# A change to a kernel

A Trainium2 kernel in Tile. Each change is traced through the code before it is run; then its result is given, and at the end why.

## The inputs

From the reference program:

~~~python
D_MODEL = 1024
BATCH = 1
SEQ = 1024
DEPTH = 2
GRID_W = 64
Q_BLOCK = 128
EPS = 1e-6
MIN_FORGET = 1e-20
A_HEADS = 6
A_KV_HEADS = 2
A_GROUP = A_HEADS // A_KV_HEADS
A_HEAD_DIM = 64
A_AXIS_DIM = A_HEAD_DIM // 2
ROPE_THETA = 10000.0
A_WIDTH = A_HEADS * A_HEAD_DIM
A_KV_WIDTH = A_KV_HEADS * A_HEAD_DIM
B_HEADS = 4
B_HEAD_DIM = 48
B_V_DIM = 2 * B_HEAD_DIM
B_QK_WIDTH = B_HEADS * 2 * B_HEAD_DIM
B_WIDTH = B_HEADS * B_V_DIM
C_HEADS = 4
C_KEY_DIM = 64
C_VAL_DIM = 64
C_KEY_WIDTH = C_HEADS * C_KEY_DIM
C_VAL_WIDTH = C_HEADS * C_VAL_DIM
C_CHUNK = 16
D_MIX = A_WIDTH + B_WIDTH + C_VAL_WIDTH
IN_SPLITS = (A_WIDTH, A_KV_WIDTH, A_KV_WIDTH,
             B_QK_WIDTH, B_QK_WIDTH, B_WIDTH,
             C_KEY_WIDTH, C_KEY_WIDTH, C_KEY_WIDTH, C_VAL_WIDTH, C_VAL_WIDTH)
IN_COLS = A_WIDTH + 2 * A_KV_WIDTH + 2 * B_QK_WIDTH + B_WIDTH + 3 * C_KEY_WIDTH + 2 * C_VAL_WIDTH
D_FF = 2816
CONV_W = 3
kernel_name = 'hymba_style_bidir_hybrid_trunk'
def setup_inputs(seed: int = 0) -> dict:
    key = jax.random.key(seed)
    ks = jax.random.split(key, 17)
    f32 = jnp.float32
    def nrm(k, shape, scale):
        return jax.random.normal(k, shape, f32) * scale
    def gain(k, shape):
        return 1.0 + 0.02 * jax.random.normal(k, shape, f32)
    return {
        'x': nrm(ks[0], (BATCH, SEQ, D_MODEL), 1.0),
        'attn_norm': gain(ks[1], (DEPTH, D_MODEL)),
        'w_in': nrm(ks[2], (DEPTH, D_MODEL, IN_COLS), D_MODEL ** -0.5),
        'a_q_norm': gain(ks[3], (DEPTH, A_HEAD_DIM)),
        'a_k_norm': gain(ks[4], (DEPTH, A_HEAD_DIM)),
        'b_q_norm': gain(ks[5], (DEPTH, B_HEAD_DIM)),
        'b_k_norm': gain(ks[6], (DEPTH, B_HEAD_DIM)),
        'b_lambda': nrm(ks[7], (DEPTH, 4, B_HEAD_DIM), 0.1),
        'b_sub_norm': gain(ks[8], (DEPTH, B_WIDTH)),
        'c_lb_logits': nrm(ks[9], (DEPTH, C_KEY_WIDTH), 0.5),
        'c_out_norm': gain(ks[10], (DEPTH, C_VAL_WIDTH)),
        'w_out': nrm(ks[11], (DEPTH, D_MIX, D_MODEL), D_MIX ** -0.5),
        'ffn_norm': gain(ks[12], (DEPTH, D_MODEL)),
        'w_up': nrm(ks[13], (DEPTH, D_MODEL, 2 * D_FF), D_MODEL ** -0.5),
        'conv_w': nrm(ks[14], (DEPTH, CONV_W, D_FF), CONV_W ** -0.5),
        'conv_b': nrm(ks[15], (DEPTH, D_FF), 0.02),
        'w_down': nrm(ks[16], (DEPTH, D_FF, D_MODEL), D_FF ** -0.5),
    }
def setup_inputs(seed=0):
    import zlib
    import numpy as np
    out = dict(_drawn_inputs(seed))
    spreads = {}
    factors = {'a_q_norm': 8.0,
     'a_k_norm': 8.0,
     'b_q_norm': 4.756,
     'b_k_norm': 4.95,
     'b_lambda': 2.768,
     'b_sub_norm': 4.349,
     'c_lb_logits': 3.367,
     'c_out_norm': 6.844,
     'ffn_norm': 2.848,
     'conv_b': 3.957}
    for name, (base, spread) in spreads.items():
        noise = np.random.default_rng([zlib.crc32(name.encode()), seed]).standard_normal(out[name].shape)
        drawn = base * np.exp(spread * noise) if base else spread * noise
        out[name] = __import__('jax').numpy.asarray(drawn.astype(out[name].dtype))
    for name, factor in factors.items():
        out[name] = (out[name] * factor).astype(out[name].dtype)
    return out
~~~

## The kernel

This version passes the check below. Parts that the changes do not touch are left out, as marked.

~~~python
import math
from contextlib import ExitStack
import concourse.bass as bass
import concourse.tile as tile
from concourse import mybir
from concourse._compat import with_exitstack
F32 = mybir.dt.float32
F32R = mybir.dt.float32r
F16 = mybir.dt.float16
U8 = mybir.dt.uint8
AF = mybir.ActivationFunctionType
ALU = mybir.AluOpType
AX = mybir.AxisListType.X
P = 128
D = 1024
T = 1024
KC = D // P
NT = T // P
DEPTH = 2
EPS = 1e-6
MIN_FORGET = 1e-20
D_FF = 2816
NFF = D_FF // P
NGRP = NFF // 2
LEVELS = (1, 2, 4, 8, 16, 32, 64)
A_H, A_KV, A_D = 6, 2, 64
B_H, B_D, B_V = 4, 48, 96
CIN = 256
PP_GA, PP_GF, PP_LB, PP_SUB = 0, 16, 32, 36
PP_CW, PP_CB, PP_N = 44, 44 + 2 * NFF * 3, 44 + 2 * NFF * 4
BR_GQ, BR_GK, BR_BQ, BR_BK, BR_CG, BR_LAM, BR_N = 0, 64, 128, 176, 224, 480, 672
NSLOT = 47
def run_ahead(main, side, ratio):
    due = 0.0
    for _ in main:
        due += ratio
        while due >= 1.0 and side is not None:
            due -= 1.0
            if next(side, False) is False:
                side = None
    if side is not None:
        for _ in side:
            pass
class Trunk:
    def __init__(self, ctx, tc, ins, out):
        self.tc, self.nc, self.i, self.out = tc, tc.nc, ins, out
        nc = tc.nc
        self.cp = ctx.enter_context(tc.tile_pool(name="const", bufs=1))
        self.u = ctx.enter_context(tc.tile_pool(name="u", bufs=NSLOT))
        self.sm = ctx.enter_context(tc.tile_pool(name="sm", bufs=4))
        self.lp = ctx.enter_context(tc.tile_pool(name="lp", bufs=1))
        self.dr = ctx.enter_context(tc.tile_pool(name="dr", bufs=1, space=bass.MemoryType.DRAM))
        self.ps2 = ctx.enter_context(tc.tile_pool(name="ps2", bufs=3, space=bass.MemoryType.PSUM))
        self.ps1 = ctx.enter_context(tc.tile_pool(name="ps1", bufs=2, space=bass.MemoryType.PSUM))
        self.n = 0
        def const(name, shape, dt=F32):
            t = self.cp.tile(shape, dt, name=name, tag=name)
            return t
        self.ident = const("ident", [P, P])
        nc.sync.dma_start(self.ident, ins["c_ident"])
        self.pp = const("pp", [P, PP_N])
        nc.sync.dma_start(self.pp, ins["p_pp"])
        self.identr = const("identr", [P, P], F32R)
        nc.vector.tensor_copy(self.identr, self.ident)
        self.ones = const("ones", [P, P])
        nc.vector.memset(self.ones, 1.0)
        self.mhalf = const("mhalf", [P, 64])
        nc.vector.memset(self.mhalf, -0.5)
        self.toep = const("toep", [P, 1920], F16)
        self.mask = const("mask", [P, 2, len(LEVELS), 64], U8)
        self.late_consts = False
        self.lbp = const("lbp", [P, DEPTH, 4])
    def slot(self, shape, dt=F32, name="u"):
        self.n += 1
        return self.u.tile(shape, dt, name=f"{name}_{self.n}", tag="u")
    def small(self, shape, dt=F32, name="s", bufs=None):
        self.n += 1
        return self.sm.tile(shape, dt, name=f"{name}_{self.n}", tag=name, bufs=bufs)
    def bank2(self, shape, dt=F32):
        self.n += 1
        return self.ps2.tile(shape, dt, name=f"pa_{self.n}", tag="pa")
    def bank1(self, shape, dt=F32):
        self.n += 1
        return self.ps1.tile(shape, dt, name=f"pb_{self.n}", tag="pb")
    def load_late_consts(self):
        nc = self.nc
        m = self.slot([P, 896], name="mtmp")
        nc.sync.dma_start(m, self.i["c_mask"])
        nc.gpsimd.tensor_copy(self.mask.rearrange("p d l t -> p (d l t)"), m)
        for j in range(2):
            w = self.slot([P, 960], name="ttmp")
            nc.sync.dma_start(w, self.i["c_toep"][j])
            nc.gpsimd.tensor_copy(self.toep[:, 960 * j : 960 * j + 960], w)
    def rsqrt(self, out, ss, n, shape):
        nc = self.nc
        nc.vector.tensor_scalar(out, ss, 1.0 / n, EPS, op0=ALU.mult, op1=ALU.add)
        w = 1
        for s in shape:
            w *= s
        e = self.mhalf[:, :w]
        nc.gpsimd.tensor_tensor(out, out, e, op=ALU.pow)
    def lower_bounds(self):
        nc = self.nc
        lg = self.pp[:, PP_LB : PP_LB + 4].rearrange("p (l q) -> p l q", l=2)
        mx = self.small([P, 2], name="lb_m", bufs=1)
        e = self.small([P, 2, 2], name="lb_e", bufs=1)
        s = self.small([P, 2], name="lb_s", bufs=1)
        nc.vector.tensor_tensor(mx, lg[:, 0, :], lg[:, 1, :], op=ALU.max)
        for l in range(2):
# ... lines 110 to 113 left out
        for l in range(2):
            nc.vector.tensor_tensor(e[:, l, :], e[:, l, :], s, op=ALU.mult)
        acc = self.small([P, 2], name="lb_a", bufs=1)
        nc.vector.tensor_copy(acc, e[:, 0, :])
        for l in range(2):
            if l:
                nc.vector.tensor_tensor(acc, acc, e[:, l, :], op=ALU.add)
            nc.vector.tensor_tensor(self.lbp[:, l, 0:2], acc, e[:, 0, :], op=ALU.subtract)
            nc.vector.tensor_scalar(self.lbp[:, l, 0:2], self.lbp[:, l, 0:2], 0.0, None, op0=ALU.max)
            nc.vector.tensor_scalar(self.lbp[:, l, 2:4], self.lbp[:, l, 0:2], -1.0, 1.0, op0=ALU.mult, op1=ALU.add)
    def norm(self, X, goff):
        nc = self.nc
        xh, xl = [], []
        acc = self.slot([P, T], name="ssq")
        for c in range(KC):
            g = self.pp[:, goff + c : goff + c + 1]
            h = self.slot([P, T], F32R, name="xh")
            lo = self.slot([P, T], F32R, name="xl")
            nc.scalar.activation(h, X[c], AF.Copy, scale=g)
            nc.vector.scalar_tensor_tensor(lo, X[c], g, h, op0=ALU.mult, op1=ALU.subtract)
            if c == 0:
# ... lines 135 to 141 left out
        ps = self.bank1([P, NT])
# ... lines 143 to 146 left out
        pb = self.bank2([P, T])
# ... lines 148 to 153 left out
        return xh, xl, r, rbc
    def piece(self, src, shape, hi_eng="act"):
        nc = self.nc
        w = self.slot(shape, name="wraw")
        nc.sync.dma_start(w, src)
        h = self.slot(shape, F32R, name="wh")
        lo = self.slot(shape, F32R, name="wl")
        if hi_eng == "act":
            nc.scalar.activation(h, w, AF.Copy)
        else:
            nc.vector.tensor_copy(h, w)
        nc.vector.tensor_tensor(lo, w, h, op=ALU.subtract)
        return h, lo
    def mm_feature_major(self, ps, wh, wl, xh, xl, ks):
        nc = self.nc
        n = len(ks)
        for j, k in enumerate(ks):
            for w, x, first, last in ((wh(k), xh[k], j == 0, False), (wh(k), xl[k], False, False), (wl(k), xh[k], False, j == n - 1)):
                for hf in range(2):
                    nc.tensor.matmul(ps[:, hf * 512 : hf * 512 + 512], w, x[:, hf * 512 : hf * 512 + 512], start=first, stop=last)
    def mm_token_major(self, ps, t, W, xh, xl, cols):
        nc = self.nc
        ts = slice(t * P, (t + 1) * P)
        for k in range(KC):
            wh, wl = W[k // 2]
            for x, w, first, last in ((xh[k], wh, k == 0, False), (xh[k], wl, False, False), (xl[k], wh, False, k == KC - 1)):
                nc.tensor.matmul(ps, x[:, ts], w[:, k % 2, :cols], start=first, stop=last)
    def weight_plan(self):
        i, plan = self.i, []
        for l in range(DEPTH):
            def group(name, cols):
                for j in range(4):
                    plan.append((i[name][l, j], [P, 2, cols]))
            def blocks(name, js):
                for j in js:
                    plan.append((i[name][l, j], [P, KC, P]))
# ... lines 190 to 205 left out
        self.raws = []
    def prefetch(self, n, raw=1):
        nc = self.nc
        want = min(len(self.plan), self.given + n + raw)
        while len(self.raws) < want:
            src, shape = self.plan[len(self.raws)]
            w = self.slot(shape, name="wraw")
            nc.sync.dma_start(w, src)
            self.raws.append(w)
            split = min(len(self.plan), self.given + n)
            while len(self.ready) < min(split, len(self.raws)):
                self.split_next()
        while len(self.ready) < min(len(self.plan), self.given + n):
            self.split_next()
    def split_next(self):
        nc = self.nc
        j = len(self.ready)
        w, shape = self.raws[j], self.plan[j][1]
        h = self.slot(shape, F32R, name="wh")
        lo = self.slot(shape, F32R, name="wl")
        nc.scalar.activation(h, w, AF.Copy)
        nc.vector.tensor_tensor(lo, w, h, op=ALU.subtract)
        self.ready.append((h, lo))
    def take(self, n=1):
        self.prefetch(n, 0)
        got = self.ready[self.given : self.given + n]
        self.given += n
        return got
    def layer_params(self, l):
        nc = self.nc
        br = self.lp.tile([P, BR_N], F32, name=f"br{l}", tag="br")
        nc.sync.dma_start(br, self.i["p_br"][l])
        self.br = br
        gb = self.lp.tile([P, 2, 2, 4, 48], F32, name=f"gb{l}", tag="gb")
        for pr in range(2):
# ... lines 241 to 246 left out
        self.gb = gb
# ... lines 248 to 250 left out
        lp = self.br[:, BR_LAM : BR_LAM + 192].rearrange("p (a b d) -> p a b d", a=2, b=2)
        pr = self.small([P, 2, 48], name="lam_p", bufs=1)
# ... lines 253 to 255 left out
        nc.vector.tensor_reduce(e, pr, axis=AX, op=ALU.add)
# ... lines 257 to 263 left out
    def proj_cvg(self, xh, xl, r):
        nc = self.nc
        W = self.take(4)
        V = [self.slot([P, NT, P], name="cv") for _ in range(2)]
        G = [self.slot([P, NT, P], name="cg") for _ in range(2)]
        for t2 in range(NT // 2):
            ps = self.bank2([P, 2, 512])
            sg = self.slot([P, 2, 256], name="csig")
            for b in range(2):
                t = 2 * t2 + b
                self.mm_token_major(ps[:, b, :], t, W, xh, xl, 512)
                for p in range(2):
                    nc.scalar.activation(V[p][:, t, :], ps[:, b, p * P : (p + 1) * P], AF.Copy, scale=r[:, t : t + 1])
                nc.scalar.activation(sg[:, b, :], ps[:, b, 256:512], AF.Sigmoid, scale=r[:, t : t + 1])
                for p in range(2):
                    o = 256 + p * P
                    nc.vector.scalar_tensor_tensor(G[p][:, t, :], ps[:, b, o : o + P], r[:, t : t + 1], sg[:, b, p * P : (p + 1) * P], op0=ALU.mult, op1=ALU.mult)
            if t2 >= 1:
                self.prefetch(t2, 1)
        for p in range(2):
            g = self.br[:, BR_CG + p * P : BR_CG + (p + 1) * P].unsqueeze(1).broadcast_to([P, NT, P])
            nc.gpsimd.tensor_tensor(G[p], G[p], g, op=ALU.mult)
        return V, G
    def proj_cz(self, l, p, xh, xl, rbc):
        nc = self.nc
        res = []
        for j in range(3):
            ((wh, wl),) = self.take()
            self.prefetch(1, 1)
            ps = self.bank2([P, T])
            self.mm_feature_major(ps, lambda k: wh[:, k, :], lambda k: wl[:, k, :], xh, xl, range(KC))
            z = self.slot([P, T], name="cz")
            nc.vector.tensor_tensor(z, ps, rbc, op=ALU.mult)
            if j == 0:
                s = self.slot([P, T], name="csg")
                nc.scalar.activation(s, z, AF.Sigmoid)
                nc.gpsimd.tensor_tensor(z, z, s, op=ALU.mult)
            else:
                nc.scalar.activation(z, z, AF.Sigmoid)
                nc.vector.tensor_scalar(z, z, self.lbp[:, l, 2 + p : 3 + p], self.lbp[:, l, p : p + 1], op0=ALU.mult, op1=ALU.add)
                nc.vector.tensor_scalar(z, z, MIN_FORGET, None, op0=ALU.max)
            res.append(z)
            yield
        self.cz = res
    def proj_a(self, xh, xl, r, tab):
        nc = self.nc
        W = self.take(4)
        out = []
        cgq, sgq, cgk, sgk = tab
        for t2 in range(NT // 2):
            ps = self.bank2([P, 2, 8, A_D])
            sq = self.slot([P, 2, 8, A_D], name="asq")
            for b in range(2):
                t = 2 * t2 + b
                self.mm_token_major(ps[:, b, :, :], t, W, xh, xl, 512)
                nc.scalar.activation(sq[:, b, :, :], ps[:, b, :, :], AF.Square, scale=r[:, t : t + 1])
                yield
            ss = self.small([P, 2, 8], name="ass")
            nc.vector.tensor_reduce(ss, sq, axis=AX, op=ALU.add)
            self.rsqrt(ss.rearrange("p b h -> p (b h)"), ss.rearrange("p b h -> p (b h)"), A_D, [16])
            nc.vector.tensor_tensor(ss, ss, r[:, 2 * t2 : 2 * t2 + 2].unsqueeze(2).broadcast_to([P, 2, 8]), op=ALU.mult)
            q = self.slot([P, 2, 8, A_D], name="aqk")
            s3 = sq
            nc.vector.tensor_tensor(q, ps, ss.unsqueeze(3).broadcast_to([P, 2, 8, A_D]), op=ALU.mult)
            tt = slice(2 * t2, 2 * t2 + 2)
            for hs, n, cg, sg in ((slice(0, 6), 6, cgq, sgq), (slice(6, 8), 2, cgk, sgk)):
                for b in range(2):
                    t = 2 * t2 + b
                    c_ = cg[:, t, :].unsqueeze(1).broadcast_to([P, n, A_D])
                    s_ = sg[:, t, :].unsqueeze(1).broadcast_to([P, n, A_D])
                    nc.gpsimd.tensor_tensor(s3[:, b, hs, :], q[:, b, hs, :], s_, op=ALU.mult)
                    nc.vector.tensor_tensor(q[:, b, hs, :], q[:, b, hs, :], c_, op=ALU.mult)
            nc.vector.tensor_tensor(q[:, :, :, 0:32], q[:, :, :, 0:32], s3[:, :, :, 32:64], op=ALU.add)
            nc.vector.tensor_tensor(q[:, :, :, 32:64], q[:, :, :, 32:64], s3[:, :, :, 0:32], op=ALU.add)
            out.append(q)
            self.prefetch(t2, 1)
        self.aqk = out
    def rope_tables(self, l):
        nc = self.nc
        cs = self.slot([P, 2, NT, A_D], name="rope")
        nc.sync.dma_start(cs, self.i["c_rope"])
        tq = self.slot([P, 2, NT, A_D], name="ropeq")
        tk = self.slot([P, 2, NT, A_D], name="ropek")
        for t, off, f in ((tq, BR_GQ, A_D**-0.5), (tk, BR_GK, 1.0)):
            g = self.br[:, off : off + A_D].unsqueeze(1).broadcast_to([P, NT, A_D])
            for j in range(2):
                nc.gpsimd.tensor_tensor(t[:, j], cs[:, j], g, op=ALU.mult)
            if f != 1.0:
                nc.gpsimd.tensor_scalar(t, t, f, 1.0, op0=ALU.mult, op1=ALU.mult)
        return tq[:, 0], tq[:, 1], tk[:, 0], tk[:, 1]
    def proj_b(self, pr, xh, xl, r):
        nc = self.nc
        W = self.take(4)
        out = []
        for t2 in range(NT // 2):
            ps = self.bank2([P, 2, 512])
            v = ps[:, :, :384].rearrange("p b (s d) -> p b s d", d=B_D)
            sq = self.slot([P, 2, 8, B_D], name="bsq")
            for b in range(2):
                t = 2 * t2 + b
                self.mm_token_major(ps[:, b, :384], t, W, xh, xl, 384)
                nc.scalar.activation(sq[:, b, :, :], v[:, b, :, :], AF.Square, scale=r[:, t : t + 1])
                yield
            ss = self.small([P, 2, 8], name="bss")
            nc.vector.tensor_reduce(ss, sq, axis=AX, op=ALU.add)
            self.rsqrt(ss.rearrange("p b h -> p (b h)"), ss.rearrange("p b h -> p (b h)"), B_D, [16])
            nc.vector.tensor_tensor(ss, ss, r[:, 2 * t2 : 2 * t2 + 2].unsqueeze(2).broadcast_to([P, 2, 8]), op=ALU.mult)
            q = self.slot([P, 2, 8, B_D], name="bqk")
            nc.vector.tensor_tensor(q, v, ss.unsqueeze(3).broadcast_to([P, 2, 8, B_D]), op=ALU.mult)
            g = self.gb[:, pr].rearrange("p j s d -> p (j s d)").unsqueeze(1).broadcast_to([P, 2, 384])
            qf = q.rearrange("p b s d -> p b (s d)")
            nc.gpsimd.tensor_tensor(qf, qf, g, op=ALU.mult)
            out.append(q)
            self.prefetch(t2, 1)
        self.bqk[pr] = out
    def proj_v(self, xh, xl, r):
        nc = self.nc
        W = self.take(4)
        self.v = []
        for t2 in range(NT // 2):
            ps = self.bank2([P, 2, 512])
            for b in range(2):
                t = 2 * t2 + b
                self.mm_token_major(ps[:, b, :], t, W, xh, xl, 512)
                v = self.slot([P, T], F32R, name="v")
                av = v[:, 0:256].rearrange("p (g s d) -> p g s d", g=2, s=2)
                pa = ps[:, b, 0:128].rearrange("p (g d) -> p g d", g=2)
                rt = r[:, t : t + 1]
                nc.scalar.activation(av[:, :, 0, :], pa, AF.Copy, scale=rt)
                nc.scalar.activation(v[:, 256:640], ps[:, b, 128:512], AF.Copy, scale=rt)
                nc.vector.scalar_tensor_tensor(av[:, :, 1, :], pa, rt, av[:, :, 0, :], op0=ALU.mult, op1=ALU.subtract)
                nc.vector.scalar_tensor_tensor(v[:, 640:1024], ps[:, b, 128:512], rt, v[:, 256:640], op0=ALU.mult, op1=ALU.subtract)
                self.v.append(v)
                yield
    def recurrence(self, p, V, G):
        nc = self.nc
        q, ff, fb = self.cz
        F = (ff, fb)
        KX, QP, TT = [], [], []
        for d in range(2):
            k = self.slot([P, T], name="kx")
            nc.vector.tensor_scalar(k, F[d], -1.0, 1.0, op0=ALU.mult, op1=ALU.add)
            KX.append(k)
        ks = self.slot([P, T], name="ksum")
        nc.gpsimd.tensor_tensor(ks, KX[0], KX[1], op=ALU.add)
        for d in range(2):
            x = self.slot([P, T], name="qp")
            nc.vector.tensor_tensor(x, q, F[d], op=ALU.mult)
            QP.append(x)
            TT.append(self.slot([P, T], name="tt"))
        yield
        A = []
        for hd in range(2):
            rows = slice(hd * 64, hd * 64 + 64)
            ps = self.bank2([P, NT, P])
            for c in range(NT):
                cs = slice(c * P, (c + 1) * P)
                nc.tensor.matmul(ps[:, c, :], ks[rows, cs], q[rows, cs], start=True, stop=True)
            a = self.slot([P, T], name="ca")
            nc.scalar.activation(a, ps.rearrange("p c t -> p (c t)"), AF.Copy)
            A.append(a)
            yield
        cur = [F[0], F[1]]
        off = 0
        for li, h in enumerate(LEVELS):
            nb = 64 // h
            for d in range(2):
                side = 1 - d
                qv = QP[d].rearrange("p (n w h) -> p n w h", w=2, h=h)
                for hd in range(2):
                    rows = slice(hd * 64, hd * 64 + 64)
                    ps = self.bank1([P, NT, nb, h])
                    for c in range(NT):
                        nc.tensor.matmul(
                            ps[:, c, :, :],
                            KX[d][rows, c * P : (c + 1) * P],
                            qv[rows, c * nb : (c + 1) * nb, side, :],
                            start=True,
                            stop=True,
                        )
                    av = A[hd].rearrange("p (c n w h) -> p c n w h", c=NT, w=2, h=h)[:, :, :, side, :]
                    m = self.mask[:, d, li, :].rearrange("p (n h) -> p n h", h=h).unsqueeze(1).broadcast_to([P, NT, nb, h])
                    nc.vector.copy_predicated(av, m, ps)
                    yield
                kv = KX[d].rearrange("p (n w h) -> p n w h", w=2, h=h)
                tv = cur[d].rearrange("p (n w) -> p n w", w=2)
                nn = T // (2 * h)
                bc = [tv[:, :, w].unsqueeze(2).broadcast_to([P, nn, h]) for w in range(2)]
                nc.vector.tensor_tensor(kv[:, :, d, :], kv[:, :, d, :], bc[1 - d], op=ALU.mult)
                nc.gpsimd.tensor_tensor(qv[:, :, 1 - d, :], qv[:, :, 1 - d, :], bc[d], op=ALU.mult)
                nx = TT[d][:, off : off + nn]
                nc.vector.tensor_tensor(nx, tv[:, :, 0], tv[:, :, 1], op=ALU.mult)
                cur[d] = nx
                yield
            off += T // (2 * h)
        KT = []
        for d in range(2):
            kt = self.slot([P, NT, P], name="kt")
            for c4 in range(2):
                ps = self.bank1([P, 4, P])
                for j in range(4):
                    c = 4 * c4 + j
                    nc.tensor.transpose(ps[:, j, :], KX[d][:, c * P : (c + 1) * P], self.ident)
                nc.scalar.activation(kt[:, 4 * c4 : 4 * c4 + 4, :], ps, AF.Copy)
            KT.append(kt)
            yield
        S = self.slot([P, 2, NT, 64], name="cs")
        for d in range(2):
            ps = self.bank1([P, NT, 64])
            order = list(range(NT - 1)) if d == 0 else list(range(NT - 1, 0, -1))
            for c in order:
                for hd in range(2):
                    rows = slice(hd * 64, hd * 64 + 64)
                    nc.tensor.matmul(ps[rows, c, :], KT[d][:, c, rows], V[:, c, rows], start=True, stop=True)
            for j, c in enumerate(order):
                to = c + 1 if d == 0 else c - 1
                if j == 0:
                    nc.vector.tensor_copy(S[:, d, to, :], ps[:, c, :])
                else:
                    nc.vector.scalar_tensor_tensor(S[:, d, to, :], S[:, d, c, :], cur[d][:, c : c + 1], ps[:, c, :], op0=ALU.mult, op1=ALU.add)
            yield
        ps = self.bank2([P, 2, NT, 64])
        for c in range(NT):
            cs = slice(c * P, (c + 1) * P)
            for hd in range(2):
                rows = slice(hd * 64, hd * 64 + 64)
                terms = [(A[hd][:, cs], V[:, c, rows])]
                if c > 0:
                    terms.append((QP[0][rows, cs], S[rows, 0, c, :]))
                if c < NT - 1:
                    terms.append((QP[1][rows, cs], S[rows, 1, c, :]))
                for j, (a, b) in enumerate(terms):
                    nc.tensor.matmul(ps[:, hd, c, :], a, b, start=j == 0, stop=j == len(terms) - 1)
            if c % 2:
                yield
        sq = self.slot([P, 2, NT, 64], name="csq")
        nc.scalar.activation(sq, ps, AF.Square)
        ss = self.small([P, 2, NT], name="css")
        nc.vector.tensor_reduce(ss, sq, axis=AX, op=ALU.add)
        sf = ss.rearrange("p h c -> p (h c)")
        self.rsqrt(sf, sf, 64, [16])
        o = self.slot([P, NT, 2, 64], name="co")
        nc.vector.tensor_tensor(o.rearrange("p c h v -> p h c v"), ps, ss.unsqueeze(3).broadcast_to([P, 2, NT, 64]), op=ALU.mult)
        of = o.rearrange("p c h v -> p c (h v)")
        nc.gpsimd.tensor_tensor(of, of, G, op=ALU.mult)
        yield
        pt = self.bank2([P, NT, P])
        for c in range(NT):
            nc.tensor.transpose(pt[:, c, :], of[:, c, :], self.ident)
        O = self.slot([P, T], name="oc")
        nc.scalar.activation(O, pt.rearrange("p c t -> p (c t)"), AF.Copy)
        self.O[6 + p] = O
        yield
    def stack(self, srcs, rows):
        nc = self.nc
        ps = self.bank2([P, NT, P], F32R)
        for t in range(NT):
            nc.tensor.transpose(ps[:rows, t, :], srcs[t], self.identr)
        o = self.slot([P, T], F32R, name="stk")
        nc.scalar.activation(o[:rows, :], ps[:rows].rearrange("p c t -> p (c t)"), AF.Copy)
        return o
    def split(self, out, src, n, w, dup):
        nc = self.nc
        if dup:
            src = src.unsqueeze(2).broadcast_to([P, n, 2, w])
            hi, lo = out[:, :, 0:2, :], out[:, :, 2:4, :]
        else:
            hi, lo = out[:, :, 0, :], out[:, :, 1, :]
        nc.scalar.activation(hi, src, AF.Copy)
        nc.vector.tensor_tensor(lo, src, hi, op=ALU.subtract)
    def prep_a(self):
        sq, sk = [], []
        for t in range(NT):
            src = self.aqk[t // 2][:, t % 2]
            s = self.slot([P, 6, 2, A_D], F32R, name="asq")
            self.split(s, src[:, 0:6, :], 6, A_D, False)
            sq.append(s)
            if t % 2 == 0:
                k = self.slot([P, 2, 2, 4, A_D], F32R, name="ask")
            self.split(k[:, t % 2], src[:, 6:8, :], 2, A_D, True)
            sk.append(k[:, t % 2])
        flat = lambda v: v.rearrange("p a d -> p (a d)")
        self.akk, self.aq = [], []
        for g in range(A_KV):
            self.akk.append([self.stack([flat(s[:, g, 2 * w : 2 * w + 2, :]) for s in sk], 2 * A_D) for w in range(2)])
            for h in range(3):
                self.aq.append(self.stack([flat(s[:, 3 * g + h]) for s in sq], 2 * A_D))
    def prep_b(self, h):
        src = self.bqk[h // 2]
        j = 4 * (h % 2)
        sq, sk = [], []
        for t in range(NT):
            v = src[t // 2][:, t % 2]
            if t % 4 == 0:
                q = self.slot([P, 4, 2, 2, B_D], F32R, name="bsq")
            if t % 2 == 0:
                k = self.slot([P, 2, 2, 4, B_D], F32R, name="bsk")
            self.split(q[:, t % 4], v[:, j : j + 2, :], 2, B_D, False)
            self.split(k[:, t % 2], v[:, j + 2 : j + 4, :], 2, B_D, True)
            sq.append(q[:, t % 4])
            sk.append(k[:, t % 2])
        flat = lambda v: v.rearrange("p a d -> p (a d)")
        q = [self.stack([flat(s[:, i]) for s in sq], 2 * B_D) for i in range(2)]
        k = [[self.stack([flat(s[:, i, 2 * w : 2 * w + 2, :]) for s in sk], 2 * B_D) for w in range(2)] for i in range(2)]
        return q, k
    def scores(self, q, kk, rows, t):
        nc = self.nc
        ps = self.bank2([P, T])
        for hf in range(2):
            hs = slice(hf * 512, hf * 512 + 512)
            for w in range(2):
                nc.tensor.matmul(ps[:, hs], q[:rows, t * P : (t + 1) * P], kk[w][:rows, hs], start=w == 0, stop=w == 1)
        return ps
    def weigh(self, Pt, acc, m, passes):
        nc = self.nc
        for k2 in range(NT // 2):
            ps = self.bank2([P, 2, 4, P])
            for kk in range(2):
                k = 2 * k2 + kk
                for t in range(4):
                    nc.tensor.transpose(ps[:, kk, t, :], Pt[t][:, k * P : (k + 1) * P], self.ident)
            pf = ps.rearrange("p k t q -> p (k t q)")
            hi = self.slot([P, 2, 512], F32R, name="pth")
            lo = self.slot([P, 2, 512], F32R, name="ptl")
            hf, lf = hi.rearrange("p k q -> p (k q)"), lo.rearrange("p k q -> p (k q)")
            nc.scalar.activation(hf, pf, AF.Copy)
            nc.vector.tensor_tensor(lf, pf, hf, op=ALU.subtract)
            for kk in range(2):
                k = 2 * k2 + kk
                ops = [(s, (hi, lo)[w][:, kk, :]) for s, w in passes(k)]
                for j, (s, x) in enumerate(ops):
                    nc.tensor.matmul(acc, s, x, start=k == 0 and j == 0, stop=k == NT - 1 and j == len(ops) - 1)
    def attend_a(self, h):
        nc = self.nc
# ... lines 598 to 600 left out
        O = self.O[c]
        for qh in range(2):
            Pt = []
            for t in range(4 * qh, 4 * qh + 4):
                ps = self.scores(self.aq[h], self.akk[g], 2 * A_D, t)
                nm = self.small([P, 1], name="nm")
                nc.vector.tensor_reduce(nm, ps, axis=AX, op=ALU.max, negate=True)
                e = self.slot([P, T], name="pa")
                z = self.small([P, 1], name="z")
                nc.scalar.activation(e, ps, AF.Exp, bias=nm, accum_out=z)
                nc.vector.reciprocal(z, z)
                nc.gpsimd.tensor_scalar(e, e, z, 1.0, op0=ALU.mult, op1=ALU.mult)
                Pt.append(e)
            acc = self.bank1([P, 512])
            self.weigh(Pt, acc, P, lambda k: [(self.v[k][:, g * P : (g + 1) * P], w) for w in range(2)])
            me = slice(64 * (h % 2), 64 * (h % 2) + 64)
            ot = slice(64 - 64 * (h % 2), 128 - 64 * (h % 2))
            tmp = self.slot([P, 512], name="oat")
            nc.scalar.activation(tmp[me, :], acc[ot, :], AF.Copy)
            nc.vector.tensor_tensor(O[me, qh * 512 : qh * 512 + 512], acc[me, :], tmp[me, :], op=ALU.add)
    def attend_b(self, h, qk, nlam, gsub):
        nc = self.nc
        q, k = qk
        slope = 2.0 ** (-8.0 * (h + 1) / B_H)
        if h == 0:
            for j in range(3):
# ... lines 627 to 649 left out
            def passes(kt):
                vh = self.v[kt][:, 256 + h * B_V : 256 + (h + 1) * B_V]
                vl = self.v[kt][:, 640 + h * B_V : 640 + (h + 1) * B_V]
                return [(vh, 0), (vh, 1), (vl, 0)]
# ... lines 654 to 675 left out
    def out_proj(self, X):
# ... lines 677 to 686 left out
        for c in range(KC):
            ((wh, wl),) = self.take()
            self.prefetch(1, 1)
            ps = self.bank2([P, T])
            self.mm_feature_major(ps, lambda k: wh[:, k, :], lambda k: wl[:, k, :], mh, ml, order)
            nc.vector.tensor_tensor(X[c], X[c], ps, op=ALU.add)
    def ffn(self, l, X):
        nc = self.nc
        xh, xl, r, rbc = self.norm(X, PP_GF + l * KC)
        pend = None
        for g in range(NGRP):
            H = []
            for j in range(2):
                f = 2 * g + j
                H.append(self.ff_chunk(l, f, xh, xl, rbc))
            if pend is not None:
                self.down(X, pend)
            pend = H
        self.down(X, pend)
    def ff_chunk(self, l, f, xh, xl, rbc):
# ... lines 707 to 711 left out
        for j in range(2):
            ((wh, wl),) = self.take()
            self.prefetch(1, 1)
            ps = self.bank2([P, T])
            self.mm_feature_major(ps, lambda k: wh[:, k, :], lambda k: wl[:, k, :], xh, xl, range(KC))
            pss.append(ps)
            if j == 0:
                g = self.slot([P, T], name="g")
                nc.vector.tensor_tensor(g, ps, rbc, op=ALU.mult)
                t = self.slot([P, T], name="t")
                nc.gpsimd.tensor_scalar(t, g, w[1], cb, op0=ALU.mult, op1=ALU.add)
                nc.vector.scalar_tensor_tensor(t[:, 1:], g[:, : T - 1], w[0], t[:, 1:], op0=ALU.mult, op1=ALU.add)
                nc.vector.scalar_tensor_tensor(t[:, : T - 1], g[:, 1:], w[2], t[:, : T - 1], op0=ALU.mult, op1=ALU.add)
                nc.scalar.activation(t, t, AF.Gelu)
                nc.gpsimd.tensor_tensor(t, t, rbc, op=ALU.mult)
        nc.vector.tensor_tensor(t, t, pss[1], op=ALU.mult)
        h = self.slot([P, T], F32R, name="hh")
        lo = self.slot([P, T], F32R, name="hl")
        nc.scalar.activation(h, t, AF.Copy)
        nc.vector.tensor_tensor(lo, t, h, op=ALU.subtract)
        return h, lo
    def down(self, X, H):
        nc = self.nc
        hh, hl = [a for a, _ in H], [b for _, b in H]
        W = self.take(2)
        self.prefetch(1, 1)
        for c in range(KC):
            wh, wl = W[c // 4]
            cs = slice((c % 4) * P, (c % 4) * P + P)
            ps = self.bank2([P, T])
            self.mm_feature_major(ps, lambda k: wh[:, k, cs], lambda k: wl[:, k, cs], hh, hl, range(2))
            nc.vector.tensor_tensor(X[c], X[c], ps, op=ALU.add)
    def layer(self, l, X, last):
        nc = self.nc
        self.layer_params(l)
        xh, xl, r, rbc = self.norm(X, PP_GA + l * KC)
        if l == 0:
            back = self.i["xT"]
            self.load_late_consts()
            self.lower_bounds()
        else:
            back = self.spill
            for c in range(KC):
                nc.sync.dma_start(back[c], X[c])
        self.O, self.bqk = [None] * KC, [None, None]
        V, G = self.proj_cvg(xh, xl, r)
        for _ in self.proj_cz(l, 0, xh, xl, rbc):
            pass
        tab = self.rope_tables(l)
        side = self.recurrence(0, V[0], G[0])
        run_ahead(self.proj_a(xh, xl, r, tab), side, 6)
        for _ in self.proj_cz(l, 1, xh, xl, rbc):
            pass
        side = self.recurrence(1, V[1], G[1])
        def main():
            for pr in range(2):
                yield from self.proj_b(pr, xh, xl, r)
            yield from self.proj_v(xh, xl, r)
        run_ahead(main(), side, 6)
        nlam, gsub = self.lam(l)
        self.prep_a()
        qkb = [None] * B_H
        for h in range(A_H):
            if h == 4:
                qkb[0] = self.prep_b(0)
            self.attend_a(h)
        for h in range(B_H):
            if h + 1 < B_H:
                qkb[h + 1] = self.prep_b(h + 1)
            self.attend_b(h, qkb[h], nlam, gsub)
            qkb[h] = None
        self.prefetch(1, 1)
        X = []
        for c in range(KC):
            x = self.slot([P, T], name="X")
            nc.sync.dma_start(x, back[c])
            X.append(x)
        self.out_proj(X)
        self.ffn(l, X)
        return X
    def run(self):
        nc = self.nc
        X = []
        for c in range(KC):
            x = self.slot([P, T], name="X")
            nc.sync.dma_start(x, self.i["xT"][c])
            X.append(x)
        self.weight_plan()
        self.spill = self.dr.tile([KC, P, T], F32, name="spill")
        for l in range(DEPTH):
            X = self.layer(l, X, l == DEPTH - 1)
        for c in range(KC):
            nc.sync.dma_start(self.out[c], X[c])
@with_exitstack
def kernel_body(ctx: ExitStack, tc: tile.TileContext, ins: dict, out: bass.AP):
    Trunk(ctx, tc, ins, out).run()
def _constants():
# ... lines 809 to 812 left out
    pos = np.stack([seq // 64, seq % 64], -1).astype(f)
    ang = (pos[..., None] * inv).astype(f).reshape(T, 32)
    c, s = np.cos(ang).astype(f), np.sin(ang).astype(f)
    rope = np.stack([np.concatenate([c, c], 1), np.concatenate([s, -s], 1)], 0)
    rope = rope.reshape(2, NT, P, A_D).transpose(2, 0, 1, 3)
    p = np.arange(P)[:, None]
    toep = -np.abs(p + 896 - np.arange(1920)[None, :])
    mask = np.zeros((P, 2, len(LEVELS), 64), np.uint8)
    tok = np.arange(P)
    for li, h in enumerate(LEVELS):
        blk, side = tok // (2 * h), (tok // h) % 2
        for d in range(2):
# ... lines 825 to 833 left out
def _layout(x, attn_norm, w_in, a_q_norm, a_k_norm, b_q_norm, b_k_norm, b_lambda, b_sub_norm,
            c_lb_logits, c_out_norm, w_out, ffn_norm, w_up, conv_w, conv_b, w_down):
    import numpy as np
    L = DEPTH
# ... lines 838 to 841 left out
    def blocks(w, cols):
        v = w[:, :, cols].reshape(L, KC, P, len(cols) // P, P)
        return v.transpose(0, 3, 2, 1, 4)
    def group(w, cols):
        v = w[:, :, cols].reshape(L, 4, 2, P, len(cols))
        return v.transpose(0, 1, 3, 2, 4)
# ... lines 848 to 851 left out
    for pr in range(2):
        a[f"w_b{2 * pr}{2 * pr + 1}"] = group(w_in, np.concatenate([r(k, 96, 96 * h) for h in (2 * pr, 2 * pr + 1) for k in ("bq", "bk")]))
    a["w_v"] = group(w_in, np.concatenate([r("av", P), r("bv", 384)]))
    rows = [np.arange(384)]
# ... lines 856 to 874 left out
def kernel(**inputs):
# ... lines 876 to 880 left out
    ins = {k: nc.dram_tensor(k, v.shape, mybir.dt.from_np(v.dtype), kind="ExternalInput").ap() for k, v in arrays.items()}
    out = nc.dram_tensor("outT", (KC, P, T), F32, kind="ExternalOutput").ap()
# ... lines 883 to 888 left out
~~~

## The check

Each version is built for the chip and then run in the instruction-level simulator with its race detector on. The run must end, and the outputs must be finite and agree with the reference within bounds. A version can fail by a data race, a semaphore race, a deadlock, NaN or inf, wrong values, a read of memory that it has not written, or a refusal by the build. The simulator fills memory that was never written with NaN and refuses most reads of bytes that still belong to an earlier tile. Tile gives a tile its slot at its first write; tiles of one tag take their slots in the order in which the code first writes them, while other ready work may be reordered; a deadlock over slots is found when the kernel is built. The race detector takes semaphore waits and drains, with what follows from them, as order. Queue order serves between TensorE's matmuls and transposes, except in the row-tile case below; on another engine it does not order a compute instruction's write after an earlier compute instruction's read, whatever the distance. It also counts as data races, when nothing orders them, two engines on one PSUM bank and 32-partition quadrant, reads included; two matmuls from different row tiles of one tiling mode into one bank and quadrant; and two Pool instructions in which different Q7 cores both read or both write the same 16 partitions, the cores being counted from each operand's start partition. A wait on an engine's compute instruction covers its earlier compute instructions. Most reads of SBUF or PSUM bytes last written under another tensor's name are refused, padding included.

## Change 1, to the kernel above

~~~diff
--- before.py
+++ after.py
@@ -64,6 +64,10 @@
         nc.vector.tensor_copy(self.identr, self.ident)
         self.ones = const("ones", [P, P])
         nc.vector.memset(self.ones, 1.0)
+        self.hsel = const("hsel", [P, 2])
+        nc.vector.memset(self.hsel, 0.0)
+        for j in range(2):
+            nc.vector.memset(self.hsel[64 * j : 64 * j + 64, j : j + 1], 1.0)
         self.mhalf = const("mhalf", [P, 64])
         nc.vector.memset(self.mhalf, -0.5)
         self.toep = const("toep", [P, 1920], F16)
@@ -407,55 +411,62 @@
         ks = self.slot([P, T], name="ksum")
         nc.gpsimd.tensor_tensor(ks, KX[0], KX[1], op=ALU.add)
         for d in range(2):
-            x = self.slot([P, T], name="qp")
-            nc.vector.tensor_tensor(x, q, F[d], op=ALU.mult)
-            QP.append(x)
+            for hf in range(2):
+                x = self.slot([P, 2, 512], name="qp")
+                hs = slice(hf * 512, hf * 512 + 512)
+                for hd in range(2):
+                    rows, other = slice(hd * 64, hd * 64 + 64), slice(64 - hd * 64, 128 - hd * 64)
+                    nc.gpsimd.memset(x[other, hd, :], 0.0)
+                    nc.vector.tensor_tensor(x[rows, hd, :], q[rows, hs], F[d][rows, hs], op=ALU.mult)
+                QP.append(x)
             TT.append(self.slot([P, T], name="tt"))
-        yield
+            yield
+        nc.vector.tensor_tensor(ks, ks, q, op=ALU.mult)
+        ps = self.bank1([P, NT, 2])
+        for c in range(NT):
+            nc.tensor.matmul(ps[:, c, :], ks[:, c * P : (c + 1) * P], self.hsel, start=True, stop=True)
+        dv = self.small([P, NT, 2], name="cdv", bufs=2)
+        nc.vector.tensor_copy(dv, ps)
         A = []
         for hd in range(2):
-            rows = slice(hd * 64, hd * 64 + 64)
-            ps = self.bank2([P, NT, P])
-            for c in range(NT):
-                cs = slice(c * P, (c + 1) * P)
-                nc.tensor.matmul(ps[:, c, :], ks[rows, cs], q[rows, cs], start=True, stop=True)
-            a = self.slot([P, T], name="ca")
-            nc.scalar.activation(a, ps.rearrange("p c t -> p (c t)"), AF.Copy)
-            A.append(a)
+            a = self.slot([P, NT, P], name="ca")
+            nc.gpsimd.tensor_tensor(
+                a, self.ident.unsqueeze(1).broadcast_to([P, NT, P]), dv[:, :, hd : hd + 1].broadcast_to([P, NT, P]), op=ALU.mult
+            )
+            A.append(a.rearrange("p c t -> p (c t)"))
             yield
         cur = [F[0], F[1]]
         off = 0
         for li, h in enumerate(LEVELS):
             nb = 64 // h
+            nn = T // (2 * h)
             for d in range(2):
                 side = 1 - d
-                qv = QP[d].rearrange("p (n w h) -> p n w h", w=2, h=h)
-                for hd in range(2):
-                    rows = slice(hd * 64, hd * 64 + 64)
-                    ps = self.bank1([P, NT, nb, h])
-                    for c in range(NT):
-                        nc.tensor.matmul(
-                            ps[:, c, :, :],
-                            KX[d][rows, c * P : (c + 1) * P],
-                            qv[rows, c * nb : (c + 1) * nb, side, :],
-                            start=True,
-                            stop=True,
-                        )
-                    av = A[hd].rearrange("p (c n w h) -> p c n w h", c=NT, w=2, h=h)[:, :, :, side, :]
-                    m = self.mask[:, d, li, :].rearrange("p (n h) -> p n h", h=h).unsqueeze(1).broadcast_to([P, NT, nb, h])
-                    nc.vector.copy_predicated(av, m, ps)
+                qv = [QP[2 * d + hf].rearrange("p e (n w h) -> p e n w h", w=2, h=h) for hf in range(2)]
+                for hf in range(2):
+                    ps = self.bank1([P, 4, 2, nb, h])
+                    for c in range(4):
+                        k = (4 * hf + c) * P
+                        nc.tensor.matmul(ps[:, c], KX[d][:, k : k + P], qv[hf][:, :, c * nb : (c + 1) * nb, side, :], start=True, stop=True)
+                    m = self.mask[:, d, li, :].rearrange("p (n h) -> p n h", h=h).unsqueeze(1).broadcast_to([P, 4, nb, h])
+                    for hd in range(2):
+                        av = A[hd][:, hf * 512 : hf * 512 + 512].rearrange("p (c n w h) -> p c n w h", c=4, w=2, h=h)[:, :, :, side, :]
+                        nc.vector.copy_predicated(av, m, ps[:, :, hd])
                     yield
                 kv = KX[d].rearrange("p (n w h) -> p n w h", w=2, h=h)
                 tv = cur[d].rearrange("p (n w) -> p n w", w=2)
-                nn = T // (2 * h)
-                bc = [tv[:, :, w].unsqueeze(2).broadcast_to([P, nn, h]) for w in range(2)]
-                nc.vector.tensor_tensor(kv[:, :, d, :], kv[:, :, d, :], bc[1 - d], op=ALU.mult)
-                nc.gpsimd.tensor_tensor(qv[:, :, 1 - d, :], qv[:, :, 1 - d, :], bc[d], op=ALU.mult)
+                nc.vector.tensor_tensor(kv[:, :, d, :], kv[:, :, d, :], tv[:, :, 1 - d].unsqueeze(2).broadcast_to([P, nn, h]), op=ALU.mult)
+                for hf in range(2):
+                    for hd in range(2):
+                        rows = slice(hd * 64, hd * 64 + 64)
+                        f = tv[rows, hf * nn // 2 : (hf + 1) * nn // 2, d].unsqueeze(2).broadcast_to([64, nn // 2, h])
+                        x = qv[hf][rows, hd, :, side, :]
+                        nc.gpsimd.tensor_tensor(x, x, f, op=ALU.mult)
                 nx = TT[d][:, off : off + nn]
                 nc.vector.tensor_tensor(nx, tv[:, :, 0], tv[:, :, 1], op=ALU.mult)
                 cur[d] = nx
                 yield
-            off += T // (2 * h)
+            off += nn
         KT = []
         for d in range(2):
             kt = self.slot([P, NT, P], name="kt")
@@ -488,10 +499,10 @@
             for hd in range(2):
                 rows = slice(hd * 64, hd * 64 + 64)
                 terms = [(A[hd][:, cs], V[:, c, rows])]
-                if c > 0:
-                    terms.append((QP[0][rows, cs], S[rows, 0, c, :]))
-                if c < NT - 1:
-                    terms.append((QP[1][rows, cs], S[rows, 1, c, :]))
+                for d in range(2):
+                    if (d == 0 and c > 0) or (d == 1 and c < NT - 1):
+                        x = QP[2 * d + c // 4]
+                        terms.append((x[:, hd, (c % 4) * P : (c % 4) * P + P], S[:, d, c, :]))
                 for j, (a, b) in enumerate(terms):
                     nc.tensor.matmul(ps[:, hd, c, :], a, b, start=j == 0, stop=j == len(terms) - 1)
             if c % 2:
~~~

### Trace

1. Hunks in order.
   - Constructor: adds `hsel` [P, 2] (8 bytes per partition), filled by three Vector memsets.
   - `recurrence` start: two `qp` tiles [P, T] become four [P, 2, 512], each filled by `nc.gpsimd.memset` and `nc.vector.tensor_tensor` on 64-row halves. There is one more yield.
   - `ks` is multiplied by `q` in place. A `bank1` tile [P, NT, 2] receives eight matmuls, and `cdv` (bufs=2, 64 bytes) copies it out.
   - `ca` is built by a Pool multiply of `ident` and `dv`; two `bank2` tiles go away.
   - Level loop: full-K matmuls into `bank1([P, 4, 2, nb, h])`, two `copy_predicated` per bank, and four half-partition Pool multiplies in place of one full one.
   - Output terms: full-row operands `x[:, hd, ...]` and `S[:, d, c, :]`.

2. `hsel`: the zero fill comes first. j=0 then writes rows 0–63 of column 0, and j=1 writes rows 64–127 of column 1. All are Vector writes to one tile, so Tile tracks the overlap. The matmul reads it under the same name. Closed by the three memsets.

3. Is the diagonal enough for A? `ks*q` summed by `hsel` gives, for token t of chunk c and head hd, the sum over that head's 64 features. That equals the old diagonal entry `ks[rows, cs]` against `q[rows, cs]`. Off the diagonal, a pair (s, t) in a 128-token chunk differs in exactly one highest bit, so one of the levels 1 to 64 covers it in one direction. The mask lines are partly left out (`_constants`), but the mask is used with the same [d, li, n, h] meaning as before. Old values off the diagonal were therefore overwritten too, and the values agree.

4. Shapes of the level loop.
   - h=1: nb=64, nn=512. `qv[hf]` is [P, 2, 256, 2, 1]; for c=3, n runs 192–255.
   - h=8: nb=8, nn=64, n count 32 per half, and `tv[rows, 32:64, d]` for hf=1.
   - h=64: nb=1, nn=8, n count 4, and `tv[rows, 4:8, d]`.
   - Each matmul output is 2·64 = 128 columns, and four of them fill 512 fp32, one bank.
   - `ps[:, :, hd]` is [P, 4, nb, h], the shape of `av` and `m`.
   - The old multiplier `bc[d]` is `tv[:, :, d]`, and `side` is `1 - d`. These match.

5. Do the full-K products mix heads? For hd=0, `other` is 64:128 and is zeroed; for hd=1 it is 0:64. Later multiplies touch only `x[rows, hd]`, so zeros stay zero and head sums stay separate. In the output, `S[:, d, c, :]` is read on all rows. `to` fills chunks 1–7 for d=0 and 6–0 for d=1, and both heads' rows come from `ps[rows, c, :]`. No unwritten byte is read and no NaN arises from them.

6. TensorE and PSUM. The 64-row level matmuls are gone, so row-tile conflicts decrease. Every new matmul is start and stop in one, so clearing the bank's written bits harms nothing. `bank1` has two buffers; the `dv` copy and the `copy_predicated` pair release them. Legal.

7. Slots: can two more `qp` tiles lock the 47?
   - Second recurrence beside `proj_b(0)`: `xh`/`xl` 16, about one for `rbc` (its line in `norm` is left out), V and G 2, O 1, `aqk` 4, `cz` 3, weights 8, `bsq` 1 make 36. KX 2, ks 1, QP 4 and TT 2 make 45. `q` and `ks` are freed before `ca` needs two.
   - At t2=2 the prefetch can ask for about 50. The last weight matmuls write only PSUM and then free 8, so work that releases slots remains ready.
   - At the start of `proj_b(1)`: 28 + weights 8 + QP 4 + A 2 + TT 2 + KT 2 + `bsq` 1 = 47 when S asks for one. The KT matmuls need only `bank1`, and they release KT. The demand is tight, with no cycle found.

8. Pool neighbours. Order traced in `recurrence`: `nc.gpsimd.tensor_tensor(ks, KX[0], KX[1], op=ALU.add)` on partitions 0–127, then `nc.gpsimd.memset(x[other, hd, :], 0.0)` with hd=0, whose operand starts at partition 64. Counted from the start partition, as the check does, the add writes partitions 64–79 with core 4 and the memset writes them with core 0. Is there an order between them? The memset reads nothing, and `x` is a new tile, while `ks` is another tile. The only wait its data needs is for the earlier owner of its slot. That owner's last accesses need not follow the add.

9. Could program order serve? The Trainium skill's GPSIMD page says consecutive Pool instructions are not a barrier between Q7 cores: a core starts its share of the next instruction while others may still be busy with the one before, unless a semaphore is waited for. Queue order therefore does not close the question. The reader of `ks` is now the Vector multiply `nc.vector.tensor_tensor(ks, ks, q, ...)`, which comes after the memsets, so no Vector wait carries the add back to Pool.

10. The same pattern in the level loop: `nc.gpsimd.tensor_tensor(x, x, f, op=ALU.mult)` with hd=1 starts at 64 and reads and writes 64–79 by core 0. `run_ahead` mixes it with `proj_a`'s full-width `nc.gpsimd.tensor_tensor(s3[:, b, hs, :], ...)` and `rsqrt`'s pow, where core 4 holds 64–79. Their tiles are disjoint, so no data dependency joins them. Some pairs get a wait through PE or Vector; no data dependency gives it to all. Among the four new multiplies only cores 0–3 appear, on 0–63 or 64–127, so those do not conflict with each other. Before the change every printed Pool instruction began at partition 0, so core and partition always agreed.

11. One doubt stays: the rule may be meant for shared bytes only. Then `x` halves keep one mapping each, and slot reuse is ordered by releases. The check's wording names 16 partitions, reads against reads included, which points to partitions rather than bytes.

12. Weighing: arithmetic, shapes, PSUM and space hold, and slots are tight but free of a cycle. The likely first failure is a data race on Pool, with the `ks` add against the first memset at partition 64 the earliest pair, and the half-row multiplies against `proj_a`'s full-width Pool work behind it. A deadlock over slots ranks well below. The forecast is a data race, held with moderate confidence.

Verdict before the run: it fails with a data race (chance of passing: 40 in 100).

### Result

The version deadlocked.

~~~text
DeadlockException: Deadlock detected!
Tile gb1_11159 (needed by I-11160, InstTensorScalarPtr from kernel.py::250) is waiting for a slot of tag 'gb' of pool 'lp' (bufs=1); all of that tag's slots are held by gb0_111.
Tile pb_173_1345 (needed by I-1346, InstMatmult from kernel.py::477) is waiting for a slot of tag 'pb' of pool 'ps1' (bufs=2); all of that tag's slots are held by pb_170_1332, pb_171_1338.
Tile wh_159_1209 (needed by I-1211, InstActivation from kernel.py::230) is waiting for a slot of tag 'u' of pool 'u' (bufs=47); all of that tag's slots are held by aqk_129_889, aqk_142_1040, aqk_157_1195, ca_120_801, ca_121_803, cg_66_277, cg_67_278, cv_64_275, cv_65_276, kx_110_763, qp_112_767, qp_113_772, qp_115_778, qp_116_783, rbc_44_220, ropek_98_712, ropeq_97_711, tt_114_777, tt_117_788, wh_100_720, wh_102_724, wh_105_730, wh_144_1054, wh_92_651, wl_101_721, wl_103_725, wl_106_731, wl_145_1055, wl_93_652, wraw_143_1052, wraw_158_1207, xh_10_129, xh_12_134, xh_15_141, xh_18_148, xh_21_155 [cut]
If the tiles on a line above must be live at the same time, raise bufs= for their tag or give some of them another tag.
  line 894, in kernel: with tile.TileContext(nc) as tc:
~~~

## Trying a fix

In proj_a at t2=2, prefetch(2, 1) has taken wraw_158 and now needs wh_159. Counted from the code, the 47 are 16 xh/xl (11 in the cut), rbc, 4 cv/cg, 2 rope tables, 8 tiles of W, 3 aqk, 4 prefetched (wraw_143, wraw_158, wh_144, wl_145), 4 qp, 2 ca, 2 tt and kx_110. The change's two extra qp took the slots for wh_159 and wl_160. The later asq and kt tiles queue behind; pb_170 and pb_171 await the kt copy, so pb_173 waits too. Step 7 counted on W leaving; the list shows it held, likely by work behind asq. Slots must be returned: prefetch only one raw piece, in proj_b also, where the counts match. The patch also gives Pool's memset and multiplies all 128 partitions, against the race of steps 8 and 10.

~~~diff
--- before.py
+++ after.py
@@ -341,5 +341,5 @@
             nc.vector.tensor_tensor(q[:, :, :, 32:64], q[:, :, :, 32:64], s3[:, :, :, 0:32], op=ALU.add)
             out.append(q)
-            self.prefetch(t2, 1)
+            self.prefetch(0, 1)
         self.aqk = out
     def rope_tables(self, l):
@@ -379,5 +379,5 @@
             nc.gpsimd.tensor_tensor(qf, qf, g, op=ALU.mult)
             out.append(q)
-            self.prefetch(t2, 1)
+            self.prefetch(0, 1)
         self.bqk[pr] = out
     def proj_v(self, xh, xl, r):
@@ -415,7 +415,7 @@
                 x = self.slot([P, 2, 512], name="qp")
                 hs = slice(hf * 512, hf * 512 + 512)
+                nc.gpsimd.memset(x, 0.0)
                 for hd in range(2):
-                    rows, other = slice(hd * 64, hd * 64 + 64), slice(64 - hd * 64, 128 - hd * 64)
-                    nc.gpsimd.memset(x[other, hd, :], 0.0)
+                    rows = slice(hd * 64, hd * 64 + 64)
                     nc.vector.tensor_tensor(x[rows, hd, :], q[rows, hs], F[d][rows, hs], op=ALU.mult)
                 QP.append(x)
@@ -458,9 +458,7 @@
                 nc.vector.tensor_tensor(kv[:, :, d, :], kv[:, :, d, :], tv[:, :, 1 - d].unsqueeze(2).broadcast_to([P, nn, h]), op=ALU.mult)
                 for hf in range(2):
-                    for hd in range(2):
-                        rows = slice(hd * 64, hd * 64 + 64)
-                        f = tv[rows, hf * nn // 2 : (hf + 1) * nn // 2, d].unsqueeze(2).broadcast_to([64, nn // 2, h])
-                        x = qv[hf][rows, hd, :, side, :]
-                        nc.gpsimd.tensor_tensor(x, x, f, op=ALU.mult)
+                    f = tv[:, hf * nn // 2 : (hf + 1) * nn // 2, d].unsqueeze(2).unsqueeze(1).broadcast_to([P, 2, nn // 2, h])
+                    x = qv[hf][:, :, :, side, :]
+                    nc.gpsimd.tensor_tensor(x, x, f, op=ALU.mult)
                 nx = TT[d][:, off : off + nn]
                 nc.vector.tensor_tensor(nx, tv[:, :, 0], tv[:, :, 1], op=ALU.mult)
~~~

After t2=2 the three aqk, one wraw, W and the recurrence come to 45 slots, or 44 once a kx is freed, so the next asq fits and W can end. At the start of proj_b(1) the count is about 45 plus bsq and S, which is 47: the tightest place left. Pool now starts every printed operand at partition 0; zeros times finite factors stay zero. A second deadlock there or in a left-out part is the main risk. Chance of passing: 70 in 100.

The patched version passed the check.

The run confirms that the patched version builds and meets the check; it was not run on a chip. The patch cures the slot deadlock by asking for fewer live tiles. In `proj_a` and `proj_b` it gives up the early work on the next weight group, except for the load of one raw piece. No run tested the `proj_b` line or the Pool hunks alone. Why W stayed held is a guess; wl_160 is counted, not printed.

## Why change 1 failed

The deciding rule is Tile's: a tile gets its slot at its first write, and tiles of one tag are first written in code order. A prefetch that cannot get its slot therefore holds back every later tile of tag `u`, including the `asq` of the next round and the `kt` that empties a PSUM bank.

Before the change the recurrence kept two `qp` tiles where it now keeps four. By the count, that left the two slots that the next `wh` and `wl` need, and their split also ends the last use of an earlier `wraw`. This count was not run alone.

On the Pool side, the check counts the Q7 cores from each operand's start partition. Every printed Pool instruction began at partition 0 before the change, which kept core and partitions together.

On a chip. The build stops while the instructions are being ordered, so no program exists and nothing reaches a chip.

The trace in hindsight. Step 7 went wrong. It counted the second recurrence and not the first, where `proj_a` runs with the two rope tables live. Its two counts also include `rbc`, whose last printed reader before the second recurrence is `proj_cz`, so by the printed lines each is one too high.

It also relied on "The last weight matmuls write only PSUM and then free 8, so work that releases slots remains ready"; the message lists their counterparts, the `proj_a` weights, as held. "About 50" against 47 was closed by that assumption alone. "The KT matmuls need only `bank1`, and they release KT" starts from a point where both `kt` are already held; the transposes before those matmuls must first be copied into `kt`, itself a `u` slot that comes after `wh`.

Step 12 repeated "free of a cycle" and ranked the Pool race of steps 8 to 10 first. The build stopped before the race detector could run on the failing version. The patched version passed with its Pool operands at partition 0, so neither run settles whether the half-row form would have been reported.

To carry over. When a change adds long-lived tiles to a shared tag, add up the live slots at every place where a generator runs beside prefetching code. Check that the next tile in first-write order can get its slot without waiting for work that needs a later tile of the tag, such as the one that evacuates PSUM.
